# A change to a kernel

A Trainium2 kernel in raw Bass. Each change is traced through the code before it is run; then its result is given, and at the end why.

## The inputs

From the reference program:

~~~python
D_MODEL = 2048
BATCH = 1
SEQ = 256
DEPTH = 2
HEAD_DIM = 128
ATTN_WIDTH = D_MODEL // 2
N_Q_HEADS = ATTN_WIDTH // HEAD_DIM
N_KV_HEADS = max(1, N_Q_HEADS // 4)
GQA_GROUP = N_Q_HEADS // N_KV_HEADS
KV_WIDTH = N_KV_HEADS * HEAD_DIM
WINDOW = 128
BLOCK = 128
GMLP_WIDTH = D_MODEL - ATTN_WIDTH
GMLP_HEAD_DIM = 128
N_GMLP_HEADS = GMLP_WIDTH // GMLP_HEAD_DIM
CHUNK = 128
IN_WIDTH = ATTN_WIDTH + 2 * KV_WIDTH + 2 * GMLP_WIDTH
D_FF = 5632
CONV_WIDTH = 3
ROPE_THETA = 10000.0
EPS = 1e-6
MASK_VALUE = -1e30
DEPTH_2 = 1
CTX_LEN = 256
GRID_W = 64
N_MOD = 6
D_MIX = D_MODEL
HY_W = D_MIX // 2
HY_GROUPS = 8
HY_ORDER = 2
HY_PROJ = (HY_ORDER + 1) * HY_W
HY_CONV = 3
HY_POS_EMB = 33
HY_FILT_H = 64
HY_TARGET = 1e-2
HY_FAST = 0.3
HY_SLOW = 1.5
SSD_W = D_MIX - HY_W
SSD_HEADDIM = 64
SSD_HEADS = SSD_W // SSD_HEADDIM
SSD_GROUPS = 2
SSD_HPG = SSD_HEADS // SSD_GROUPS
SSD_STATE = 128
SSD_CONV = 3
SSD_CHUNK = 128
SSD_XBC = SSD_W + 2 * SSD_GROUPS * SSD_STATE
def setup_inputs(seed=0):
    out = dict(first_inputs(seed))
    for name, value in second_inputs(seed + 1).items():
        if name != "x":
            out[name + "_2"] = value
    return out
def setup_inputs(seed=0):
    import zlib
    import numpy as np
    out = dict(_drawn_inputs(seed))
    spreads = {}
    factors = {'norm1_g': 3.058,
     'q_norm_g': 8.0,
     'k_norm_g': 8.0,
     'sink': 8.0,
     'sgu_ln_g': 8.0,
     'sgu_ln_b': 8.0,
     'b_s': 7.067,
     'attn_out_g': 5.664,
     'sgu_out_g': 5.943,
     'norm2_g': 5.311,
     'conv_b': 8.0,
     'ctx_2': 6.403,
     'c_ctx_2': 8.0,
     'norm1_w_2': 11.172,
     'hy_conv_b_2': 37.171,
     'filt_freq_2': 2.672,
     'hy_norm_w_2': 56.856,
     'ssd_conv_b_2': 64.0,
     'ssd_d_2': 64.0,
     'ssd_norm_w_2': 56.0,
     'norm2_w_2': 11.215}
    for name, (base, spread) in spreads.items():
        noise = np.random.default_rng([zlib.crc32(name.encode()), seed]).standard_normal(out[name].shape)
        drawn = base * np.exp(spread * noise) if base else spread * noise
        out[name] = jnp.asarray(drawn.astype(out[name].dtype))
    for name, factor in factors.items():
        out[name] = (out[name] * factor).astype(out[name].dtype)
    return out
~~~

## The kernel

This version passes the check below. Parts that the changes do not touch are left out, as marked.

~~~python
import math
import numpy as np
D, TOK, TT, P = 2048, 256, 2, 128
KT = D // P
CH = 512
NS = 4
HD, NQ, NKV = 128, 8, 2
DFF = 5632
FT = DFF // P
NPAIR = DFF // CH
EPS = 1e-6
HYW = SSW = 1024
HY_EMB, HY_HID = 33, 64
NH, PH = 16, 64
SEG = 64
DFF2 = 8192
def shape_constants():
# ... lines 18 to 43 left out
    for name, m in (("dft", [np.cos(ang), np.sin(ang)]), ("idft", [np.cos(ang).T / TOK, np.sin(ang).T / TOK])):
        c[name] = np.stack([v.astype(f32).reshape(TT, P, TOK).transpose(1, 0, 2) for v in m], 1).copy()
    return c
def program(nc, t, out):
    import concourse.bass as bass
    from concourse import mybir
    F32, F32R = mybir.dt.float32, mybir.dt.float32r
    ALU, ACT = mybir.AluOpType, mybir.ActivationFunctionType
    X_AXIS = mybir.AxisListType.X
    ds = bass.ds
    base = [(nc.sbuf_base + 31) // 32 * 32]
    def sb(name, shape, dtype=F32, at=None):
        size = 4 * int(np.prod(shape[1:]))
        if at is None:
            at = base[0]
            base[0] = at + (size + 31) // 32 * 32
        return nc.alloc_sbuf_tensor_at(name, shape, dtype, offset=at), at
    def sbt(name, shape, dtype=F32, at=None):
        return sb(name, shape, dtype, at)[0]
    x_sb = sbt("x_sb", [P, TT, D])
    raw, lo, hi, at_raw, at_hi = [], [], [], [], []
    for s in range(NS):
        r, at = sb(f"w_raw{s}", [P, 4, CH])
        raw.append(r)
        at_raw.append(at)
        lo.append(sbt(f"w_lo{s}", [P, 4, CH], F32R, at))
        r, at = sb(f"w_hi{s}", [P, 4, CH], F32R)
        hi.append(r)
        at_hi.append(at)
    ident = sbt("ident_sb", [P, P])
    cos, at_cos = sb("cos_sb", [P, TT, 64])
    sin = sbt("sin_sb", [P, TT, 2, 64])
    band, at_band = sb("band_sb", [P, TT, TOK])
    one = sbt("one", [P, 1])
    table, at_table = sb("table", [P, 408])
    staged = sbt("staged", [P, 5, P])
    mod = sbt("mod", [P, 96, 2])
    b_ada = sbt("b_ada_sb", [P, 96])
    silu_c = sbt("silu_c", [P, 2, KT])
    st = lambda n, k: sbt(n, [P, k])
    x_parts, x_ss, x_rstd = sbt("x_parts", [P, TT, 4]), st("x_ss", TT), st("x_rstd", TT)
    nhalf = st("nhalf", 16)
    head_ss, head_rstd = st("head_ss", 20), st("head_rstd", 20)
    q_rstd = [head_rstd[:, 12 * g:12 * g + 8].rearrange("p (t h) -> p t h", t=TT) for g in range(2)]
    k_rstd = head_rstd[:, 8:12].rearrange("p (t h) -> p t h", t=TT)
    sink = st("sink_sb", NQ)
    row_max, neg_max, sink_less = (sbt(n, [P, 2, TT, 4]) for n in ("row_max", "neg_max", "sink_less"))
    sums, sink_exp, r_den = (sbt(n, [P, 2, TT, 4]) for n in ("sums", "sink_exp", "r_den"))
    ln_stats = sbt("ln_stats", [P, TT, 2, 6])
    ln_mv = sbt("ln_mv", [P, TT, 2])
    ln_var, ln_rstd = st("ln_var", TT), st("ln_rstd", TT)
    half_ss = sbt("half_ss", [P, 2, TT, 2])
    half_sum = sbt("half_sum", [P, 2, TT])
    half_rstd = sbt("half_rstd", [P, 2, TT])
    table2 = sbt("table2", [P, 192])
    scale2 = sbt("scale2", [P, 3, KT])
    c_parts, c_ss, c_rstd = sbt("c_parts", [P, TT, 4]), st("c_ss", TT), st("c_rstd", TT)
    dt_b = sbt("dt_b", [P, 32], at=at_band + 1280)
    a_log = sbt("a_log", [P, 32], at=at_band + 1408)
    d_res = sbt("d_res", [P, NH], at=at_band + 1792)
# ... lines 104 to 111 stand in the diff
        nonlocal a
        r = sbt(name, shape, dtype, a)
        a += 4 * int(np.prod(shape[1:]))
        return r
    at_qk = a
    qk = ar("qk", [P, TT, 10, HD])
    attn = sbt("attn", [P, TT, 1024], at=at_qk)
    v_sb = ar("v_sb", [P, TT, NKV * HD])
    at_gv = a
    gv = ar("gv", [P, TT, 1024])
    gu = ar("gu", [P, TT, 1024])
    at_rope = a
    rope_c = ar("rope_c", [P, 2, TT, 2, 64])
    rope_s = ar("rope_s", [P, 2, TT, 2, 64])
    at_roped = a
    roped = ar("roped", [P, TT, 10, HD])
    at_qkT = a
    qkT = ar("qkT", [P, 10, TOK])
    gated = sbt("gated", [P, TT, 1024], at=at_qkT)
    at_s0 = a
    s0 = ar("scores0", [P, TT, 4, TOK])
    scores = [s0, sbt("scores1", [P, TT, 4, TOK], at=at_roped)]
    squares = sbt("squares", [P, TT, 4, HD], at=at_s0)
    ws_raw = sbt("ws_raw", [P, 8, P], at=at_s0)
    gqk = sbt("gqk", [P, 2, 2, 64], at=at_s0 + 6144)
    at_pT = a
    pT = ar("pT", [P, TT, 4, TT, P])
    rope_t = sbt("rope_t", [P, 2, TT, 4, 64], at=at_pT)
    at_ln = a
    ln_g = ar("ln_g", [P, 1024])
    ln_b = ar("ln_b", [P, 1024])
    wsT = ar("wsT", [P, 8, P])
    assert a <= U + 88 * KB
    junk_first = sbt("junk_first", [P, CH], at=at_roped)
    junk_attn = sbt("junk_attn", [P, CH], at=at_rope)
    junk_o = sbt("junk_o", [P, CH], at=at_ln + 4096)
    junk_down = [sbt("junk_down0", [P, CH], at=U + 110 * KB), sbt("junk_down1", [P, CH], at=U + 32 * KB)]
    n1_h = [sbt("n1_h0", [P, 12, TOK], F32R, U + 88 * KB), sbt("n1_h1", [P, 4, TOK], F32R, U)]
    n1_l = [sbt("n1_l0", [P, 12, TOK], F32R, U + 100 * KB), sbt("n1_l1", [P, 4, TOK], F32R, U + 4 * KB)]
    mix_h = [sbt("mix_h0", [P, 8, TOK], F32R, at_s0), sbt("mix_h1", [P, 8, TOK], F32R, U + 88 * KB)]
    mix_l = [sbt("mix_l0", [P, 8, TOK], F32R, at_pT), sbt("mix_l1", [P, 8, TOK], F32R, U + 96 * KB)]
    def n1_high(kt):
        return n1_h[kt // 12][:, kt % 12]
    def n1_low(kt):
        return n1_l[kt // 12][:, kt % 12]
    def mix_high(kt):
        return mix_h[kt // 8][:, kt % 8]
    def mix_low_(kt):
        return mix_l[kt // 8][:, kt % 8]
    def n2_high(kt):
        return in_h[:, kt]
    def n2_low(kt):
        return in_l[:, kt]
    ah = sbt("ah", [P, FT, TOK], F32R, at=U)
    a = U + 4 * FT * TOK
    at_a = a
    act = ar("act", [P, FT, TOK])
    al = sbt("al", [P, FT, TOK], F32R, at=at_a)
    y = [ar(f"y{i}", [P, TT, CH]) for i in range(2)]
    cv = [ar(f"conv{i}", [P, 4, TOK]) for i in range(2)]
    a = U + 112 * KB
    at_sum0 = a
    at_junk2 = a + 4 * CH
# ... lines 175 to 181 stand in the diff
    diag = sbt("diag", [P, TT, P], at=at(88))
    x_n = sbt("x_n", [P, TT, D], at=at(88))
    ctx_first = sbt("ctx_first", [P, TT, D], at=at_gv)
    ada_sum = [sbt("ada_sum0", [P, CH], at=at_sum0), sbt("ada_sum1", [P, CH], at=at_junk2)]
    cond_rows = sbt("cond_rows", [P, 2, P], at=at_sum0)
    ada_last = [sbt(f"ada_last{i}", [P, CH], at=at(60 + 2 * i)) for i in range(2)]
    ctx_sb = sbt("ctx_sb", [P, TT, D], at=at(88))
    yB = [sbt(f"yB{i}", [P, TT, CH], at=at(32 + 4 * i)) for i in range(2)]
    cvB = [sbt(f"cvB{i}", [P, 4, TOK], at=at(40 + 4 * i)) for i in range(2)]
    yC = [sbt(f"yC{i}", [P, TT, CH], at=at(32 + 4 * i)) for i in range(2)]
    cvC = [sbt(f"cvC{i}", [P, 4, TOK], at=at(40 + 4 * i)) for i in range(2)]
    hy = [sbt(f"hy{i}", [P, TT, HYW], at=at(64 + 8 * i)) for i in range(3)]
    xs = [sbt(f"xs_{n}", [P, TT, SSW], at=at(88 + 8 * i)) for i, n in enumerate(("x", "ctx"))]
    zg = sbt("zg", [P, TT, SSW], at=at(96))
    states = sbt("states", [P, 2, SSW], at=at(104))
    bcT = sbt("bcT", [P, 4, TOK], at=at(48))
    b_ctx = sbt("b_ctx", [P, TT, TOK], at=at(52))
    dtn = [sbt(f"dt_{n}", [P, 4, 32], at=at(54 + i / 2)) for i, n in enumerate(
        ("raw", "abs", "exp", "w", "w2", "series", "relu", "dt", "da", "cum", "wc"))]
    dt_raw, dt_abs, dt_exp, dt_w, dt_w2, dt_q, dt_relu, dt_v, dt_da, dt_cum, dt_wc = dtn
    dt_T = sbt("dt_T", [32, 2, TOK], at=at(48))
    xw = [sbt(f"xw{i}", [P, TT, SSW], at=at(72 + 8 * i)) for i in range(2)]
    xdt = [sbt(f"xdt{i}", [P, TT, SSW], at=at(32 + 8 * i)) for i in range(2)]
    off_t = [sbt(f"off_t{i}", [P, CH], at=at(60 + 2 * i)) for i in range(2)]
    dlh = [sbt(f"dlh{i}", [P, 2, 3 * P], at=at(3 * i)) for i in range(2)]
    decays = [sbt(f"decays{i}", [P, 2, 3 * P], at=at(6 + 3 * i)) for i in range(2)]
    cbm = sbt("cbm", [P, 2, 2, 3 * P], at=at(12))
    FC = 256
    flt_h0, flt_q, flt_sum, flt_dif = (sbt(n, [P, TT, FC], at=at(80 + 2 * i)) for i, n in enumerate(("flt_h0", "flt_q", "flt_sum", "flt_dif")))
    flt_decay = sbt("flt_decay", [P, TT, FC], at=at(104))
    flt_w = sbt("flt_w", [HY_HID, 2, FC], at=at(106))
    flt_b = [sbt(f"flt_b{i}", [P, FC], at=at((108, 111)[i])) for i in range(2)]
    flt_r = sbt("flt_r", [P, FC], at=at(110))
    Yf = [[sbt(f"Yf{c}{i}", [P, TT, CH], at=at(32 + 8 * c + 4 * i)) for i in range(2)] for c in range(2)]
    Yt = [sbt(f"Yt{i}", [P, TT, CH], at=at(48 + 4 * i)) for i in range(2)]
    hy_sq = sbt("hy_sq", [P, TT, HYW], at=at(0))
    feats = sbt("feats_sb", [HY_EMB, TOK], at=at(104))
    hdn_a, hdn_n = sbt("hdn_a", [HY_HID, TOK], at=at(105)), sbt("hdn_n", [HY_HID, TOK], at=at(106))
    hdn = [sbt("hdn0", [HY_HID, TOK], at=at(107)), sbt("hdn1", [HY_HID, TOK], at=at(109))]
    g_rows = [sbt(f"g_rows{i}", [P, D], at=at(104)) for i in range(2)]
    g_diags = [sbt(f"g_diag{i}", [P, 4, P], at=(at_junk2, at_sum0)[i]) for i in range(2)]
    g_diag = g_diags[0]
    hid_h = sbt("hid_h", [P, KT, TOK], F32R, at(32))
    hid_l = sbt("hid_l", [P, KT, TOK], F32R, at(48))
    n2_f = sbt("n2_f", [P, KT, TOK], at=at(32))
    y2 = [sbt(f"y2_{i}", [P, TT, CH], at=at(88 + 4 * i)) for i in range(2)]
    res_t = [sbt(f"res_t{i}", [P, TT, CH], at=at(80 + 4 * i)) for i in range(2)]
    f_norm = sbt("f_norm", [P, D], at=at(64))
    x_g = sbt("x_g", [P, TT, 3 * CH], at=at(0))
    y_sum = [sbt(f"y_sum{i}", [P, TT, CH], at=at((96, 100, 72, 76)[i])) for i in range(4)]
    junk2 = sbt("junk2", [P, CH], at=at_junk2)
    fdft = sbt("fdft_sb", [P, 2, TT, P], at=at_junk2)
    masks = sbt("masks_sb", [P, 5, P], at=at_cos)
    fw1 = sbt("fw1", [HY_EMB, HY_HID], at=at_band + 1024)
# ... lines 236 to 266 left out
    idft_in, fnorm_in, x_up = sem("idft_in"), sem("fnorm_in"), sem("x_up")
    dft_in, flt_in, flt_taps, k_made, k_stored, k_in = (sem(n) for n in ("dft_in", "flt_in", "flt_taps", "k_made", "k_stored", "k_in0"))
    k_in = [k_in, sem("k_in1")]
    mt_used, y_done = sem("mt_used"), sem("y_done")
# ... lines 271 to 351 left out
    def product_place(l, stage, c, n):
        return place(PRODUCT_AT[l, stage, c, n])
    def later_place(l, stage, c, n, ahead):
        count, last = {"in": (4, 7), "o": (16, 1), "dn": (DN, 4)}[stage]
        c, n = c + (n + ahead) // count, (n + ahead) % count
        if c == last:
            l, stage, c = {"in": (l, "o", 0), "o": (l, "up", 0), "dn": (l + 1, "in", 0)}[stage]
        return product_place(l, stage, c, n)
    def up_place(off, rb, what):
        pos = off + (UP_ORDER.index(what) if what in UP_ORDER else UP_L + UP_ORDER.index(f"p{int(what[1:]) - 8}"))
        return pos % NS, rb + pos // NS
    def val(engine, v):
        return v if isinstance(v, int) else engine.snap(v)
    def up_iterations(engine, l, pair):
        pair(0, None, UP_AT[l] % NS, UP_AT[l] // NS + 1, l * ADA_LAYER + ADA_SINGLE // 4, 2, None)
        at0 = UP_AT[l] + UP_L
        with engine.Fori(0, (NPAIR - 1) // 2) as jj:
            j = engine.snap(jj * 2 + 1)
            rb = engine.snap(jj * (2 * UP_L // NS) + (at0 // NS + 1))
            i = engine.snap(jj + (l * ADA_LAYER + ADA_UP // 4))
            pair(j, engine.snap(jj * 2), at0 % NS, rb, i, 0, engine.snap(jj + (l * ADA_LAYER + ADA_UP // 4 - 1)))
            pair(engine.snap(jj * 2 + 2), j, at0 % NS + UP_L, rb, i, 2, None)
    def rows(w, r0, n, c0, width=CH):
        return w[ds(r0, n * P), ds(c0, width)].rearrange("(k p) n -> p k n", p=P)
    w_in2 = t["w_in"].rearrange("l r n -> (l r) n")
    w_o2 = t["w_o"].rearrange("l r n -> (l r) n")
    w_up2 = t["w_up"].rearrange("l r n -> (l r) n")
    w_dn2 = t["w_down"].rearrange("l r n -> (l r) n")
    w_ada2 = t["w_ada_2"][0]
    def layer_rows(name, l, n):
        return t[name][ds(l, 1)].rearrange("o (r p) -> (o r) p", p=P)
    W_X, W_H, W_Z = 3 * HYW, 0, 3 * HYW + SSW + 512 + 32
    CHUNKS = [(W_X, 24, CH), (W_X + CH, 28, CH), (W_X + 2 * CH, 32, 256), (W_X + 3 * CH, None, 32)]
    CHUNKS += [(W_H + c * CH, 4 * c, 0) for c in range(6)] + [(W_Z + c * CH, None, 0) for c in range(2)]
    DT = 3
    SHARED = 4
    FIRST = [0, 4, 8, 12] + [13 + 5 * c for c in range(8)]
    OUT0 = FIRST[-1] + 5
    OUT = [(0, 2), (0, 3), (1, 2), (1, 3), (0, 0), (0, 1), (1, 0), (1, 1)] + [(c, k) for c in (2, 3) for k in range(4)]
    OUT_FIRST = [min(n for n in range(16) if OUT[n][0] == c) for c in range(4)]
    OUT_LAST = [max(n for n in range(16) if OUT[n][0] == c) for c in range(4)]
    MLP0 = OUT0 + 16
    MLP_ORDER = []
    for n in range(32):
        MLP_ORDER.append(f"p{n}")
        if n % 6 == 2 and n < 24:
            MLP_ORDER.append(f"a{n // 6}")
    MLP_L = len(MLP_ORDER)
    MLP_ADA = {6 * k + 1 + h: (k, h) for k in range(4) for h in range(2)}
    MLP_TOTAL, MLP_MOD, MLP_DIAG, MLP_SPREAD, MLP_ROWS = 22, 23, 24, 25, 26
    assert MLP_L % NS == 0
    def mlp_at(what):
        return MLP0 + MLP_ORDER.index(what)
    def mlp_product(n):
# ... lines 406 to 412 stand in the diff
    def pieces_of(j):
        return [(FIRST[j] + i, q) for i, q in enumerate([0] if j == DT else range(4) if j < SHARED else (0, 1, None, 2, 3))]
    def ring(n, q=0):
        return n % NS, q * (MLP_L // NS) + (R2 + n // NS)
    def numbered(names, first):
        return {n: (i % 2, first + i // 2) for i, n in enumerate(names)}
    HY_CH = range(SHARED, SHARED + 6)
    conv_jobs = [(n, s) for n in range(3) for s in "xc"] + [(n, "x") for n in HY_CH]
    tiles_of = lambda job: 2 if job == (2, "c") else 4
    def back_units(job):
        return 0 if job == (2, "x") else 1 if job == (2, "c") else 2
    FLT_A = [-4, -1, 2, 4, 6, 8, 10, 12]
    FLT_B = [-3, 0, 3, 5, 7, 9, 11, 13]
    order = ["tab", "tab2", "f1", "f2"] + [("ctx", i) for i in range(8)]
    order += [("nm", 0)] + [("x", i) for i in range(6)] + [("nm", 1), ("x", 6), ("x", 7), ("nm", 2)]
    NM_AHEAD = {("F", 0, "c"): 3, ("B", 0, "c"): 4, ("F", 1, "c"): 5, ("B", 1, "c"): 6, ("F", 2, "x"): 7}
    for n in list(range(3)) + list(HY_CH):
        streams = "xc" if n < 3 else "x"
        for way, units in (("F", lambda s: tiles_of((n, s)) // 2), ("B", lambda s: back_units((n, s)))):
            for s in streams:
                if (way, n, s) in NM_AHEAD:
                    order.append(("nm", NM_AHEAD[way, n, s]))
                order += [(way, n, s, u) for u in range(units(s))]
    order += [("E", h, d) for h in range(NH) for d in range(2)]
    order += [("g", i) for i in range(4)]
    order += [("z", 1, i) for i in range(TT)] + [("ssd", i) for i in range(4)] + [("z", 2, i) for i in range(TT)]
    order += [("hy", i) for i in range(4)] + [("n2", i) for i in range(8)]
    UNITS = numbered(order, UL + 2)
    assert len(order) % 2 == 0
    MLP_U = UL + 2 + len(order) // 2
    uses = [[], []]
    for n in range(SHARED):
        uses[0].append(("in", n, "c"))
        uses[1].append(("in", n, "x"))
    for n in range(SHARED, 12):
        uses[n % 2].append(("in", n, "x"))
    for g in range(2):
        uses[g].append(("y", g))
    Z_PAIRS = [(0, 1), (2, 0), (1, 2), (0, 1)]
    for z, pairs in enumerate(Z_PAIRS):
        for m, p in enumerate(pairs):
            if p < 2:
                uses[p].append(("Z", z, m))
    for c in range(4):
        uses[c % 2].append(("out", c))
    USES = {u: (p, counts[p] + i) for p in range(2) for i, u in enumerate(uses[p])}
    MLP_A = [counts[p] + len(uses[p]) for p in range(2)]
    side_uses = [[], []]
    for b in range(2):
        for s in range(8):
            side_uses[b] += [("h", s), ("dft", s)]
        side_uses[b] += (["cum"], ["dt"])[b] + [("state", d) for d in range(2)] + ([("ada", ADA_BLOCK), ("ada", ADA_BLOCK + 1)], [])[b] + ["CB"] + [("off", g, i) for g in range(2) for i in range(TT)]
        side_uses[b] += [("conv", o, c) for o in range(2) for c in range(2)]
        side_uses[b] += (["root"], [])[b]
# ... lines 467 to 496 left out
    def _(sp):
# ... lines 498 to 590 left out
                        ada_load(n)
        def piece2(n, src):
            s, r = ring(n)
            piece(src, s, r)
        for k in range(2):
            piece2(k, rows(w_in_b, k * CH, 4, CHUNKS[0][0]))
        sp.dma_start(dt_b[:], t["dt_bias_2"].rearrange("o d h -> o (d h)").to_broadcast([P, 32])).then_inc(params2, 16)
        sp.dma_start(a_log[:], t["a_log_2"].rearrange("o d h -> o (d h)").to_broadcast([P, 32])).then_inc(params2, 16)
        sp.dma_start(d_res[:], t["ssd_d_2"].to_broadcast([P, NH])).then_inc(params2, 16)
        def filter_load(s):
            o, ch = s // 4, slice(s % 4 * FC, (s % 4 + 1) * FC)
            sp.wait_ge(flt_taps, s)
            w3 = t["filt_w3_2"][0].rearrange("k (o d n) -> k o d n", o=2, d=2)
            sp.dma_start(flt_w[:], w3[:, o, :, ch]).then_inc(flt_in, 16)
            sp.dma_start(flt_decay[:], t["decay"][:, :, ch]).then_inc(flt_in, 16)
            sp.dma_start(flt_b[s % 2][:], t["hy_bias_2"][:, o, ch].to_broadcast([P, FC])).then_inc(flt_in, 16)
        def filter_store(s):
            sp.wait_ge(k_made, s + 1)
            sp.dma_start(k_store[s, :, 0], flt_sum[:]).then_inc(k_stored, 16)
            sp.dma_start(k_store[s, :, 1], flt_dif[:]).then_inc(k_stored, 16)
        def filter_moves(n):
            for s in range(8):
                if n == max(3, FLT_A[s] + 5) and s < 7:
                    filter_load(s + 1)
                if n == max(3, FLT_B[s] + 5):
                    filter_store(s)
        sp.wait_ge(sin_s, 2)
        filter_load(0)
        for j, (col, _, _) in enumerate(CHUNKS):
            if j == DT:
                s, r = ring(FIRST[j])
                for h in range(2):
                    sp.wait_ge(w_free[s][h], r)
                    sp.dma_start(dt_view(raw[s], h), w_in_b[h * D // 2:(h + 1) * D // 2, col:col + 32].rearrange("(k p) n -> p k n", p=P)).then_inc(w_loaded[s][h], 16)
                filter_moves(FIRST[j])
                continue
            for n, s in pieces_of(j):
                if n < 2:
                    continue
                if s is None:
                    i, k = ADA2[n]
                    piece2(n, rows(w_ada2, k * CH, 4, i * CH))
                else:
                    piece2(n, rows(w_in_b, s * CH, 4, col))
                filter_moves(n)
        def out_piece(n):
            c, k = OUT[n]
            piece2(OUT0 + n, rows(w_out_b, k * CH, 4, c * CH))
        for n in range(2):
            out_piece(n)
        for n in (2, 3):
            for h in range(2):
                sp.wait_ge(w_free[ring(OUT0 + n)[0]][h], ring(OUT0 + n)[1])
        sp.wait_ge(k_stored, 16 * 16)
        for o in range(2):
# ... lines 646 to 653 stand in the diff
            out_piece(n)
            if n == 8:
                sp.dma_start(f_norm[:], t["final_norm_w_2"].rearrange("(o n) -> o n", o=1).to_broadcast([P, D])).then_inc(fnorm_in, 16)
        with sp.Fori(0, 4) as q:
            r = sp.snap(q * (MLP_L // NS) + R2)
            for m, what in enumerate(MLP_ORDER):
                n = int(what[1:])
                c, k = n // NS % 4, n % NS
                if what[0] == "a":
                    src = rows(w_ada2, n * CH, 4, q * CH + ADA_GATE * CH)
                elif n < 16:
                    src = rows(w1_b, k * CH, 4, q * D + c * CH)
                else:
                    src = rows(w2_b, q * D + k * CH, 4, c * CH)
                piece(src, (MLP0 + m) % NS, r + (MLP0 + m) // NS)
        for i, c in ((0, 3), (0, 0), (0, 1), (0, 2), (1, 3), (1, 2)):
            sp.wait_ge(*(((final_a, c + 1) if i == 0 and c < 3 else (final_s, (1 if i == 0 else 5 - c)))))
            src = x_sb[:, i, c * CH:(c + 1) * CH] if c == 3 else x_g[:, i, c * CH:(c + 1) * CH]
            sp.dma_start(out[0, i * P:(i + 1) * P, c * CH:(c + 1) * CH], src).then_inc(stored, 16)
        sp.wait_ge(stored, 16 * 8)
    @block.gpsimd
    def _(pool):
        def root(k, dst, src, width):
            pool.wait_ge(stat, k)
            nc.gpsimd.tensor_tensor(dst, src, nhalf[:, 0:width], ALU.pow).then_inc(rstd, 1)
        nc.gpsimd.memset(nhalf[:], -0.5)
        nc.gpsimd.memset(one[:], 1.0)
        pool.drain()
        pool.sem_inc(one_s, 1)
        for l in range(2):
            s8 = l * 8
            root(s8 + 1, x_rstd[:], x_ss[:], TT)
            root(s8 + 2, head_rstd[:, 8:12], head_ss[:, 8:12], 4)
            root(s8 + 3, head_rstd[:, 0:8], head_ss[:, 0:8], 8)
            root(s8 + 4, head_rstd[:, 12:20], head_ss[:, 12:20], 8)
            root(s8 + 5, ln_rstd[:], ln_var[:], TT)
            root(s8 + 6, half_rstd[:, 0], half_sum[:, 0], TT)
            root(s8 + 7, half_rstd[:, 1], half_sum[:, 1], TT)
            root(s8 + 8, x_rstd[:], x_ss[:], TT)
        root(17, c_rstd[:], c_ss[:], TT)
        root(18, x_rstd[:], x_ss[:], TT)
        root(19, rstd2[:, 0, 0:4], ss2[:, 0, 0:4], 4)
        root(20, rstd2[:, 1], ss2[:, 1], 16)
        root(21, x_rstd[:], x_ss[:], TT)
        for i in range(TT):
            root(22 + i, x_rstd[:, i:i + 1], x_ss[:, i:i + 1], 1)
    @block.scalar
    def _(act_):
        def split_hi(s, r, n=4):
            for h in range(2):
                ks = slice(2 * h, min(2 * h + 2, n))
                act_.wait_ge(w_loaded[s][h], r * 16)
                nc.scalar.activation(hi[s][:, ks], raw[s][:, ks], ACT.Copy).then_inc(w_hi[s][h], 1)
        def gained_hi(l, u0, n, col, dst):
            for i in range(n // 2):
# ... lines 709 to 953 left out
        def split_hi2(n, q=0):
            s, r = ring(n, q)
            for h in range(2):
                act_.wait_ge(w_loaded[s][h], r * 16)
                v = (lambda w: dt_view(w, h)) if n == FIRST[DT] else lambda w: w[:, 2 * h:2 * h + 2]
                nc.scalar.activation(v(hi[s]), v(raw[s]), ACT.Copy).then_inc(w_hi[s][h], 1)
# ... lines 960 to 985 left out
        whole_features([("x", i) for i in range(8)], in_f, in_h)
        for j in range(12):
# ... lines 988 to 1027 left out
            for st_ in ("xc" if j < SHARED else "x"):
                p, k = USES["in", j, st_]
                for i in range(TT):
# ... lines 1031 to 1033 left out
                    else:
                        cols = 256 if (j, st_) == (2, "c") else CH
                        a = nc.scalar.activation(conv_buffers(j, st_)[0][:, i, 0:cols], acc[p][i][:, 0:cols], ACT.Copy)
                a.then_inc(acc_free[p], 1)
        for g in range(2):
            with act_.Fori(0, 4) as hp:
                for m in range(2):
                    h = act_.snap(hp * 2 + (8 * g + m))
                    for d in range(2):
                        b, k = UNITS["E", 0, d]
                        if d == 0:
                            act_.wait_ge(mt_used, h + 1)
# ... lines 1046 to 1064 left out
        for name, kt0, col in (("ssd", 8, V_SSD), ("hy", 0, V_HY)):
# ... lines 1066 to 1068 left out
            for i in range(4):
                b, k = UNITS[name, i]
                act_.wait_ge(t_full[b], k)
                for f in range(2):
                    kt = 2 * i + f
                    a = nc.scalar.activation(in_h[:, kt0 + kt], tb[b][:, f * TOK:(f + 1) * TOK], ACT.Copy, scale=table2[:, col + kt:col + kt + 1])
# ... lines 1075 to 1095 left out
        for i in range(8):
            act_.wait_ge(n2_s, i + 1)
            for kt in (2 * i, 2 * i + 1):
                a = nc.scalar.activation(in_h[:, kt], n2_f[:, kt], ACT.Identity, bias=mod[:, 48 + kt, 0:1])
            a.then_inc(part2_hi, 1)
        def hidden(q, last):
            kq = q * 4 if last else act_.snap(q * 4)
            for n in range(32):
                if not (last and n >= 30):
                    s, r = ring(mlp_product(n + 2), q)
                    for h in range(2):
                        act_.wait_ge(w_loaded[s][h], r * 16)
                        nc.scalar.activation(hi[s][:, 2 * h:2 * h + 2], raw[s][:, 2 * h:2 * h + 2], ACT.Copy).then_inc(w_hi[s][h], 1)
# ... lines 1109 to 1140 left out
    def _(dve):
        def split_lo(s, r, n=4):
            for h in range(2):
                ks = slice(2 * h, min(2 * h + 2, n))
                dve.wait_ge(w_hi[s][h], r)
                nc.vector.tensor_tensor(lo[s][:, ks], raw[s][:, ks], hi[s][:, ks].bitcast(F32), ALU.subtract).then_inc(w_lo[s][h], 1)
# ... lines 1147 to 1163 left out
        def modulate(i, both):
            dve.wait_ge(ada_post, i + 1)
            if both:
# ... lines 1167 to 1203 left out
        def block_scales(which):
# ... lines 1205 to 1207 left out
            for m in which:
                kt, c, v = ((16, 0, V_N1), (16, 1, V_N1), (64, 0, V_N2))[m]
                nc.vector.scalar_tensor_tensor(scale2[:, m], mod[:, kt:kt + KT, c], 1.0, table2[:, v:v + KT], ALU.add, ALU.mult)
# ... lines 1211 to 1525 left out
        def split_lo2(n):
            s, r = ring(n)
            for h in range(2):
                dve.wait_ge(w_hi[s][h], r)
                v = (lambda w: dt_view(w, h)) if n == FIRST[DT] else lambda w: w[:, 2 * h:2 * h + 2]
                nc.vector.tensor_tensor(v(lo[s]), v(raw[s]), v(hi[s]).bitcast(F32), ALU.subtract).then_inc(w_lo[s][h], 1)
# ... lines 1532 to 1592 left out
        def per_head(x):
            return x.unsqueeze(3).to_broadcast([P, TT, NH, PH])
# ... lines 1595 to 1641 left out
        for i in range(8):
# ... lines 1643 to 1647 left out
            nc.vector.tensor_tensor(in_l[:, two], in_f[:, two], in_h[:, two].bitcast(F32), ALU.subtract).then_inc(part2_lo, 1)
        dve.sem_inc(mt_used, 2)
# ... lines 1650 to 1652 left out
        for j in range(12):
            for n, s in pieces_of(j):
# ... lines 1655 to 1685 left out
                if (j, s) == (SHARED + 1, 3):
# ... lines 1687 to 1689 left out
                    for d in range(2):
                        nc.vector.tensor_tensor(by_head(xw[d]), by_head(xs[1]), per_head(dt_wc[:, 0:2, d * NH:(d + 1) * NH]), ALU.mult).then_inc(xw_s, 1)
                if (j, s) == (11, 1):
                    b, k = UNITS["B", 9, "x", 1]
                    dve.wait_ge(t_free[b], k + 1)
                    for d in range(2):
                        nc.vector.tensor_tensor(by_head(xdt[d]), by_head(xs[0]), per_head(dt_v[:, 0:2, d * NH:(d + 1) * NH]), ALU.mult)
                    nc.vector.tensor_tensor(by_head(xs[0]), by_head(xs[0]),
                                            d_res[:].unsqueeze(1).to_broadcast([P, TT, NH]).unsqueeze(3).to_broadcast([P, TT, NH, PH]), ALU.mult)
# ... lines 1699 to 1712 left out
        def head_steps(h, m):
            step = lambda i, d: dt_da[:, i, ds(h + d * NH, 1)]
# ... lines 1715 to 1724 left out
        for g in range(2):
# ... lines 1726 to 1731 left out
            if g == 1:
                head_steps(NH - 1, 1)
                head_products(NH - 2, g, 0)
                head_products(NH - 1, g, 1)
        for g in range(2):
            for i in range(TT):
                ch = slice(g * CH, (g + 1) * CH)
                for d in range(2):
                    dve.wait_ge(side_full[d], SIDE[d]["off", g, i] + 1)
                    nc.vector.tensor_tensor(off_t[d][:].rearrange("p (h w) -> p h w", w=PH), side[d][:].rearrange("p (h w) -> p h w", w=PH),
                                            dt_cum[:, i, d * NH + 8 * g:d * NH + 8 * g + 8].unsqueeze(2).to_broadcast([P, 8, PH]), ALU.mult).then_inc(side_free[d], 1)
# ... lines 1743 to 1746 left out
                dve.wait_ge(y_done, g + 1)
# ... lines 1748 to 1779 left out
        def mix_low(m):
            name, kt0, col = (("ssd", 8, V_SSD), ("hy", 0, V_HY))[m]
            for i in range(4):
                b, _ = UNITS[name, i]
                dve.wait_ge(part2_hi, 16 + 4 * m + i + 1)
                for f in range(2):
                    kt = 2 * i + f
                    a = nc.vector.scalar_tensor_tensor(in_l[:, kt0 + kt], tb[b][:, f * TOK:(f + 1) * TOK], table2[:, col + kt:col + kt + 1],
                                                       in_h[:, kt0 + kt].bitcast(F32), ALU.mult, ALU.subtract)
# ... lines 1789 to 1816 left out
        def gated_add(g, p, c, banks, free):
            ch = slice(c * CH, (c + 1) * CH)
            for i in range(TT):
                a = nc.vector.tensor_tensor(res_t[p][:, i], banks[i][:], g_rows[g][:, ch], ALU.mult)
# ... lines 1821 to 1833 left out
        def block_n2_low(i):
            dve.wait_ge(part2_hi, 24 + i + 1)
            for kt in (2 * i, 2 * i + 1):
                a = nc.vector.scalar_tensor_tensor(in_l[:, kt], n2_f[:, kt], mod[:, 48 + kt, 0:1], in_h[:, kt].bitcast(F32), ALU.add, ALU.subtract)
# ... lines 1838 to 1848 left out
        def hidden(q, last):
            hq = 8 * q if last else dve.snap(q * 8)
            for n in range(32):
                if not (last and n >= 30):
                    s, r = ring(mlp_product(n + 2), q)
                    for h in range(2):
                        ks = slice(2 * h, 2 * h + 2)
                        dve.wait_ge(w_hi[s][h], r)
                        nc.vector.tensor_tensor(lo[s][:, ks], raw[s][:, ks], hi[s][:, ks].bitcast(F32), ALU.subtract).then_inc(w_lo[s][h], 1)
# ... lines 1858 to 1864 left out
                if n % NS == 3:
# ... lines 1866 to 1869 left out
                    if n >= 16:
                        banks, free = sum_banks[SUM_AT[c]], sum_free[SUM_AT[c]]
                        if last and c < 3:
                            gated_add(1, p, c, banks, free)
                        elif last:
                            continue
                        else:
                            for i in range(TT):
                                a = nc.vector.tensor_tensor(y_sum[c][:, i], y_sum[c][:, i], banks[i][:], ALU.add)
# ... lines 1879 to 1930 left out
    def _(pe):
        def product(p, s, r, high, low, k0, first, final):
            for k in range(4):
# ... lines 1934 to 1936 left out
                for i in range(TT):
                    tok = slice(i * P, (i + 1) * P)
                    nc.tensor.matmul(acc[p][i][:], high(kt)[:, tok], hi[s][:, k], start=(kt == first), stop=False)
                    nc.tensor.matmul(acc[p][i][:], high(kt)[:, tok], lo[s][:, k], start=False, stop=False)
                    last = nc.tensor.matmul(acc[p][i][:], low(kt)[:, tok], hi[s][:, k], start=False, stop=(kt == final))
                if k % 2 == 1:
                    last.then_inc(w_free[s][k // 2], 1)
        def ada_total(i, both):
            pe.wait_ge(ada_mod, i + 1)
            pe.wait_ge(ada_sums, i + 1)
            n = 2 if both else 1
# ... lines 1948 to 1992 left out
        for l in range(2):
# ... lines 1994 to 2041 left out
            for c in range(7):
                p = take_acc("in", c)
                for s in range(NS):
                    if c == 0:
                        chunk_ready(l, U_N1, s)
                    product(p, *product_place(l, "in", c, s), n1_high, n1_low, 4 * s, 0, KT - 1)
# ... lines 2048 to 2093 left out
            for n, (c, k) in enumerate(O_SEQ):
# ... lines 2095 to 2100 left out
                product(ACC[l, "o", c][0], *product_place(l, "o", 0, n), mix_high, mix_low_, 4 * k, 0, KT - 1)
# ... lines 2102 to 2120 left out
            def up_pair(j, before, off, rb, i, q0, total):
                def up_product(n):
                    product((vp, gp)[n // 4], *up_place(off, rb, f"p{n}"), n2_high, n2_low, 4 * (n % 4), 0, KT - 1)
# ... lines 2124 to 2145 left out
                    if c == 0:
                        pe.wait_ge(al_s, l * DN + i + 1)
                    k = DN_KT[i] if c == 0 else i
                    first, final = (4 * DN_KT[0], 4 * DN_KT[-1] + 3) if c == 0 else (0, FT - 1)
                    product(p, *product_place(l, "dn", c, i), lambda kt: ah[:, kt], lambda kt: al[:, kt], 4 * k, first, final)
                    if (c, i) == (0, 0):
                        turn_chunk(NPAIR - 1, 1)
                    if (c, i) == (1, 1):
                        if l == 0:
                            turn_tables(1)
                        else:
                            pe.wait_ge(staged2, 16 * 12)
                            turn2("tab", [staged[:, 0]])
                            turn2("tab2", [staged[:, 1]])
                    if l == 0 and c > 0 and i == 2:
                        added("dn", c - 1)
                        turn_x(1, U_N1, c - 1)
                    if (l, c) == (1, 2) and i in (3, 6):
                        b = fill(f"f{i // 3}")
                        if i == 3:
                            pe.wait_ge(filt_in, 16 * 7)
                            last = nc.tensor.matmul(tb[b][0:HY_HID, 0:TOK], fw1[:], feats[:], start=True, stop=True)
                        else:
                            pe.wait_ge(sin_s, 1)
                            last = nc.tensor.matmul(tb[b][0:HY_HID, 0:TOK], fw2[:], hdn[0][:], start=True, stop=True)
                        last.then_inc(t_full[b], 1)
                    if (c, i) in DN_TOTAL:
                        total = l * ADA_LAYER + DN_TOTAL[c, i]
                        ada_total(total, total < ADA_BOTH)
                    if l == 1 and c == 3 and 6 <= i <= 9:
                        pe.wait_ge(ctx_n, 2)
                        for u in (2 * (i - 6), 2 * (i - 6) + 1):
                            turn2(("ctx", u), [ctx_sb[:, j, kt * P:(kt + 1) * P] for kt in (2 * u, 2 * u + 1) for j in range(TT)])
        def product2(n, k0, streams, q=0, first=0, final=KT - 1, frees=True):
            s, r = ring(n, q)
            for h in range(2):
                pe.wait_ge(w_lo[s][h], r)
                wh, wl = hi[s][:, 2 * h:2 * h + 2], lo[s][:, 2 * h:2 * h + 2]
                for banks, h_, l_, cols in streams:
                    for k in range(2):
                        kt = k0 + 2 * h + k
                        for i in range(TT):
                            tok = slice(i * P, (i + 1) * P)
                            o = banks[i][:, 0:cols]
                            nc.tensor.matmul(o, h_[:, kt, tok], wh[:, k, 0:cols], start=(kt == first), stop=False)
                            nc.tensor.matmul(o, h_[:, kt, tok], wl[:, k, 0:cols], start=False, stop=False)
                            last = nc.tensor.matmul(o, l_[:, kt, tok], wh[:, k, 0:cols], start=False, stop=(kt == final))
                if frees:
                    last.then_inc(w_free[s][h], 1)
        def product_features(n, k0, banks, q):
            s, r = ring(n, q)
            for k in range(4):
                kt, h = k0 + k, k // 2
                if k % 2 == 0:
# ... lines 2200 to 2213 stand in the diff
            s, r = ring(n)
            for h in range(2):
                pe.wait_ge(w_lo[s][h], r)
                wh, wl = dt_view(hi[s], h), dt_view(lo[s], h)
                for banks, h_, l_, done in streams:
                    o = banks[0][0:32, 0:TOK]
                    for k in range(KT // 2):
                        kt = KT // 2 * h + k
                        nc.tensor.matmul(o, wh[:, k], h_[:, kt], start=(kt == 0), stop=False)
                        nc.tensor.matmul(o, wl[:, k], h_[:, kt], start=False, stop=False)
                        last = nc.tensor.matmul(o, wh[:, k], l_[:, kt], start=False, stop=(kt == KT - 1))
                    if done is not None and h == 1:
                        last.then_inc(done, 1)
                last.then_inc(w_free[s][h], 1)
        def turn_dt():
            for s in "xc":
                read(("in", DT, s))
            o = fill_side(1, "dt")
            for m in range(2):
                for i in range(TT):
                    at_ = 32 * (2 * m + i)
                    last = nc.tensor.transpose(o[:, at_:at_ + 32], dt_T[:, m, i * P:(i + 1) * P], ident[0:32, 0:32])
            last.then_inc(side_full[1], 1)
        def take(use):
            p, k = USES[use]
            pe.wait_ge(acc_free[p], k)
            return p
        def read(use):
            p, k = USES[use]
            pe.wait_ge(acc_free[p], k + 1)
        def emptied(u):
            b, k = UNITS[u]
            pe.wait_ge(t_free[b], k + 1)
        def fill_side(b, use):
            k = SIDE[b][use]
            if k > 0:
                pe.wait_ge(side_free[b], k)
            return side[b]
        def turn_x2(u):
            pe.wait_ge(xn_ready, 2)
            turn2(("x", u), [x_n[:, j, kt * P:(kt + 1) * P] for kt in (2 * u, 2 * u + 1) for j in range(TT)])
        def forward(n, s):
            read(("in", n, s))
            y_ = conv_buffers(n, s)[0]
            for u in range(tiles_of((n, s)) // 2):
                turn2(("F", n, s, u), [y_[:, i, f * P:(f + 1) * P] for f in (2 * u, 2 * u + 1) for i in range(TT)])
        def backward(n, s):
            cv_ = conv_buffers(n, s)[1]
            for u in range(tiles_of((n, s)) // 2):
                emptied(("F", n, s, u))
            if (n, s) == (2, "c"):
                turn2(("B", n, s, 0), [cv_[:, f, i * P:(i + 1) * P] for i in range(TT) for f in range(2)])
            else:
                for i in range(TT):
                    turn2(("B", n, s, i), [cv_[:, f, i * P:(i + 1) * P] for f in range(4)])
        LE, GT, ONES, LT, GE = range(5)
        def running_sums():
            o = fill_side(0, "cum")
            pe.wait_ge(da_s, 1)
            for m in range(2):
                near = ((LE, GE), (GT, LT))[m]
                for i in range(TT):
                    for d in range(2):
                        at_ = 64 * m + 32 * i + NH * d
                        other = (i == 1) == ((m == 0) == (d == 0))
                        col = lambda k: dt_da[:, 2 * m + k, d * NH:(d + 1) * NH]
                        last = nc.tensor.matmul(o[:, at_:at_ + NH], masks[:, near[d]], col(i), start=True, stop=not other)
                        if other:
                            last = nc.tensor.matmul(o[:, at_:at_ + NH], masks[:, ONES], col(1 - i), start=False, stop=True)
# ... lines 2283 to 2321 left out
        for j in range(12):
            cols = CHUNKS[j][2]
            streams = [(acc[take(("in", j, "x"))], in_h, in_l, 32 if j == DT else CH)]
            if j < SHARED:
                streams.append((acc[take(("in", j, "c"))], hc_h, hc_l, cols))
# ... lines 2327 to 2371 left out
        def head_sums(h, m):
            pe.wait_ge(dlh_s, h + 1)
            for d in range(2):
# ... lines 2375 to 2377 left out
                own = ((0, 0), (2 * P, P)) if d == 0 else ((P, 0), (2 * P, 2 * P))
                across = P if d == 0 else 0
                for at_, l0 in own:
# ... lines 2381 to 2385 left out
        def head_outputs(h, g, m, at_):
# ... lines 2387 to 2392 left out
            last.then_inc(mt_used, 1)
        head_sums(0, 0)
        for g in range(2):
# ... lines 2396 to 2401 left out
            if g == 1:
                head_sums(NH - 1, 1)
                head_outputs(NH - 2, g, 0, 6 * PH)
                head_outputs(NH - 1, g, 1, 7 * PH)
            nc.tensor.sem_inc(y_done, 1)
# ... lines 2407 to 2433 left out
        def inverse(z):
            o, c = z // 2, z % 2
            pe.wait_ge(yf_s, z + 1)
            for i in range(TT):
                o_ = fill_side(i, ("conv", o, c))
                for m in range(2):
                    for ft in range(TT):
                        last = nc.tensor.matmul(o_[:], idft[:, m, ft, i * P:(i + 1) * P], Yf[c][m][:, ft], start=(m + ft == 0), stop=(m + ft == 2))
# ... lines 2442 to 2454 left out
        pe.wait_ge(idft_in, 16)
# ... lines 2456 to 2467 left out
        for n, (c, k) in enumerate(OUT):
# ... lines 2469 to 2476 left out
            product2(OUT0 + n, 4 * k, [(acc[c % 2], in_h, in_l, CH)], 0, 4 * OUT[OUT_FIRST[c]][1], 4 * OUT[OUT_LAST[c]][1] + 3)
# ... lines 2478 to 2487 left out
        def last_rows(banks):
            for i in range(TT):
                tok = slice(i * P, (i + 1) * P)
                for n in (30, 31):
                    s, r = ring(mlp_product(n), 3)
                    for k in range(4):
# ... lines 2494 to 2496 left out
                        nc.tensor.matmul(banks[i][:], hid_h[:, kt, tok], hi[s][:, k], start=False, stop=False)
                        nc.tensor.matmul(banks[i][:], hid_h[:, kt, tok], lo[s][:, k], start=False, stop=False)
                        last = nc.tensor.matmul(banks[i][:], hid_l[:, kt, tok], hi[s][:, k], start=False, stop=(kt == KT - 1))
# ... lines 2500 to 2564 left out
~~~

## The check

Each version is built for the chip and then run in the instruction-level simulator with its race detector on. The run must end, and the outputs must be finite and agree with the reference within bounds. A version can fail by a data race, a semaphore race, a deadlock, NaN or inf, wrong values, a read of memory that it has not written, or a refusal by the build. The simulator fills memory that was never written with NaN and refuses most reads of bytes that still belong to an earlier tile.

## Change 1, to the kernel above

~~~diff
--- before.py
+++ after.py
@@ -104,8 +104,8 @@
     filt = sbt("filt", [HY_HID, 3])
     not_first = st("not_first_sb", 1)
     ss2, rstd2 = sbt("ss2", [P, 2, 16]), sbt("rstd2", [P, 2, 16])
-    in_hl, U = sb("in_hl", [P, 2, KT, TOK], F32R)
-    in_h, in_l = in_hl[:, 0], in_hl[:, 1]
+    in_hl, U = sb("in_hl", [P, KT, 2, TOK], F32R)
+    in_h, in_l = in_hl[:, :, 0], in_hl[:, :, 1]
     KB = 1024
     a = U + 8 * KB
     def ar(name, shape, dtype=F32):
@@ -175,7 +175,7 @@
     a += 8 * CH
     assert a <= nc.sbuf_usable_end, (a, nc.sbuf_usable_end)
     at = lambda kb: U + int(kb * 1024)
-    in_f = sbt("in_f", [P, KT, TOK], at=at(16))
+    in_f = sbt("in_f", [P, KT, TOK], at=at(32))
     hc_h = sbt("hc_h", [P, KT, TOK], F32R, at(64))
     hc_f = sbt("hc_f", [P, KT, TOK], at=at(48))
     hc_l = sbt("hc_l", [P, KT, TOK], F32R, at(48))
@@ -406,7 +406,7 @@
         return mlp_at(f"p{n}") if n < 32 else MLP_L + mlp_at(f"p{n - 32}")
     s_hyb, s_fw = (OUT0 + 2) % NS, (OUT0 + 3) % NS
     K = [[sbt(f"K{o}{i}", [P, TT, HYW], at=(at_raw, at_hi)[i][(s_hyb, s_fw)[o]]) for i in range(2)] for o in range(2)]
-    idft = sbt("idft_sb", [P, 2, TT, TOK], at=at(18))
+    idft = sbt("idft_sb", [P, 2, TT, TOK], at=at(8))
     k_store = nc.dram_tensor("k_store", (8, P, 2, TT, FC), F32, kind="Internal").ap()
     R2 = RING1 // NS + 1
     ADA2 = {FIRST[j] + 2: (ADA_BLOCK + (j - SHARED) // 4, (j - SHARED) % 4) for j in range(SHARED, 12)}
@@ -646,8 +646,8 @@
             for m in range(2):
                 for q in range(4):
                     sp.dma_start(K[o][m][:, :, q * FC:(q + 1) * FC], k_store[4 * o + q, :, m]).then_inc(k_in[o], 16)
-            if o == 0:
-                sp.dma_start(idft[:], t["idft"]).then_inc(idft_in, 16)
+        sp.wait_ge(y_done, 2)
+        sp.dma_start(idft[:], t["idft"]).then_inc(idft_in, 16)
         for n in range(2, 16):
             if n < 4:
                 sp.wait_ge(yf_s, 2 * n - 2)
@@ -2200,14 +2200,13 @@
                     pe.wait_ge(w_lo[s][h], r)
                 for f in range(4):
                     cols = slice(f * P, (f + 1) * P)
-                    both = banks[f][:].rearrange("p (a n) -> p a n", a=2)
-                    own = banks[f][:, 0:TOK]
+                    pair, own = in_hl[:, kt].rearrange("p a n -> p (a n)"), banks[f][:, 0:TOK]
                     if kt < KT - 1:
-                        nc.tensor.matmul(both, hi[s][:, k, cols], in_hl[:, :, kt], start=(kt == 0), stop=False)
-                        last = nc.tensor.matmul(own, lo[s][:, k, cols], in_hl[:, 0, kt], start=False, stop=False)
+                        nc.tensor.matmul(banks[f][:], hi[s][:, k, cols], pair, start=(kt == 0), stop=False)
+                        last = nc.tensor.matmul(own, lo[s][:, k, cols], in_h[:, kt], start=False, stop=False)
                     else:
-                        nc.tensor.matmul(own, lo[s][:, k, cols], in_hl[:, 0, kt], start=False, stop=False)
-                        last = nc.tensor.matmul(both, hi[s][:, k, cols], in_hl[:, :, kt], start=False, stop=True)
+                        nc.tensor.matmul(own, lo[s][:, k, cols], in_h[:, kt], start=False, stop=False)
+                        last = nc.tensor.matmul(banks[f][:], hi[s][:, k, cols], pair, start=False, stop=True)
                 if k % 2 == 1:
                     last.then_inc(w_free[s][h], 1)
         def product_dt(n, streams):
~~~

### Trace

1. Hunks in order.
- H1: `in_hl` goes from [P, 2, KT, TOK] to [P, KT, 2, TOK]; same 32 KiB at U. `in_h[:, kt]` moves from U + kt KiB to U + 2kt KiB; `in_l[:, kt]` from U + (16+kt) KiB to U + (2kt+1) KiB.
- H2: `in_f` (16 KiB) moves from at(16), the old `in_l`, to at(32)..at(48).
- H3: `idft` (2·2·256·4 = 4 KiB) moves from at(18)..at(22) to at(8)..at(12).
- H4: the `idft` load moves behind all K loads and gains `sp.wait_ge(y_done, 2)`.
- H5: `product_features` reads `in_hl[:, kt]` flattened to 512 columns and writes `banks[f][:]`.

2. H5, legality and values. `in_hl[:, kt]` is [P, 2, 256], contiguous, so "p (a n)" merges. The moving operand has 512 float32r columns in SBUF; the output is 512 fp32. The Trainium skill, "PSUM — Partial Sum Buffer", limits one matmul output to one bank of 512 fp32: it fits. Columns 0..255 get hi·in_h, columns 256..511 hi·in_l, as with `both`. At kt=0 `start=True` covers the whole bank, then `own` adds lo·in_h; at kt=7 both add; at kt=15 `own` goes first and the full matmul has `stop=True`. `in_h[:, kt]` equals the old `in_hl[:, 0, kt]`. The `w_free` increments are untouched. Arithmetic is the same.

3. H1, views. `h_[:, kt, tok]` in `product2` and `h_[:, kt]` in `product_dt` index [P, KT, TOK] with a kt step of 512 elements; the last dimension stays contiguous. `in_l[:, two]` is a two-run pattern, legal on VectorE. Every printed user goes by name, so values follow the new layout. Only the overlays on U..U+32 KiB can change.

4. H1, first stage: `n2_high` and `n2_low` use `in_h`, `in_l`. Before, both together covered at(0..32); after, the same bytes. Overlaid: `n1_h1`, `n1_l1` at(0..8), `qk`/`attn` at(8..18), `v_sb` at(18..20), `gv` at(20..28), `gu` at(28..36), and later `ah` at(0..44). Chunk kt 0..3 now spans at(0..8) instead of at(0..4) plus at(16..20). Does an early chunk hit a live tile? The n2 features follow the "o" products, which consume `mix_h`/`mix_l` made from `attn` and `gated`; those tiles are consumed by then. `ah` is written over the region in both layouts; its waits are left out. No printed line shows an order tied to a particular kt.

5. H2: who lives at(32..48) while `in_f` is live? `in_f` is written in `whole_features([("x", i) ...], in_f, in_h)` on ScalarE and read by `tensor_tensor(in_l[:, two], in_f[:, two], in_h[:, two]...)` on VectorE. The same bytes hold `yB`/`yC` at(32..40), `cvB`/`cvC` at(40..48), `xdt`, `junk_down1` at(32..34) and `ah` kt 32..43.
- Against `ah`: `ah` is read by the last "dn" products on the tensor engine; the x units come from `turn_x2` after `xn_ready`, and ScalarE reads them after `t_full`. The old `in_f` at(16..32) also lay in `ah`, under that same chain, which covers all kt since matmuls complete in order.
- Against `yB`: ScalarE writes `conv_buffers(j, st_)[0][:, i, 0:cols]` after `acc` is full for j=0. That product reads `in_l` for kt 0..15, so it needs all eight VectorE subtractions (`part2_lo`), which are the last reads of `in_f`. The chain is VectorE read → `part2_lo` → product → ScalarE write. For the "c" stream, ScalarE's write waits for `w_free`, which at j=0 only the x matmuls increment (the context pass has `frees=False`), so it follows the x matmuls of kt 14, 15. The signal lines are left out, but for the x stream the data dependence closes it.
- Against `cvB`: written after `forward`, which has `read(("in", n, s))`; later still.
- Against `junk_down1`: its writer is left out; it belongs to the down stage, which precedes `x_n`.
- `hc_f` begins at at(48), where `in_f` ends: no overlap.
The subtraction is now out of place, with no overlap between `in_l` and `in_f`.

6. H3 and H4: `idft` at(8..12). Overlays: `decays0` at(6..9), `decays1` at(9..12), `hy_sq` at(0..8), `cbm` at(12..18) (2·2·384·4 = 6 KiB), `dlh` at(0..6). So `idft` lands on both `decays` tiles, touching neither `hy_sq` nor `cbm`. Is the DMA ordered behind the last readers of `decays`? `y_done` is incremented by `nc.tensor.sem_inc(y_done, 1)` once per g, reaching 2 after `head_outputs(NH - 1, g, 1, 7 * PH)`. The same skill page warns that a sequencer-only increment can fire while an earlier matmul is in flight. The page counts sem ops as sequencer-only, and `y_done` is raised by `sem_inc`. VectorE already relies on it: `dve.wait_ge(y_done, g + 1)` precedes its use of the y accumulators. Whether `head_outputs` reads `decays` directly is in lines left out. If it waits on a VectorE product of the last head, ScalarE and VectorE accesses to `decays` are ordered before the increment in either case. This stays the open risk, of modest size.

7. Deadlock from the new wait. SP has issued `out_piece(0)`, `out_piece(1)` and 16 K loads before it. The head loops use no ring piece; FIRST[-1] = 48, OUT0 = 53, and pieces up to 54 are issued. `y_done` needs nothing SP issues later. `pe.wait_ge(idft_in, 16)` comes after the second increment. SP's next waits, `yf_s` ≥ 2 and 4, follow anyway. `idft_in` has one DMA; `y_done` ≥ 2 is its final value, met by exactly both increments. No cycle and no ambiguous wait.

8. `idft` against the mix features. ScalarE writes `in_h[:, kt0 + kt]`, "ssd" with kt0 = 8, "hy" with kt0 = 0. New layout: ssd fills at(16..32), hy fills at(0..16). `idft` at(8..12) is kt 4, 5, high and low, a hy chunk. The hy features derive from all four `inverse(z)`, pass through tensor-engine turns and `t_full`, so every `idft` read precedes the write of kt 4, 5. The unit order puts ("hy", i) after ("z", 2, i). The ssd writes avoid `idft` entirely; at(18) would have been kt 9, which explains the move.

9. Remaining overlays. Ssd chunk kt 8 covers at(16..18), part of `cbm`; before, `in_h` kt 12..15 covered at(12..16), also `cbm`, and kt 8..11 `decays`. The ssd features depend on `y_done`, after the heads. Hy features at(0..8) overwrite `hy_sq` in both layouts for the ScalarE side; `in_l` kt 0..3 now lands there too, written on VectorE after `dve.wait_ge(part2_hi, 16 + 4 * m + i + 1)`, hence after the root, which itself follows the last read of `hy_sq`. `x_g` at(0..12) is written after `gated_add` for the same columns, so after the banks of their down products of q=3 are full, behind the last `product_features`. `n2_f` at(32) and `hid_h` are unmoved. No space grows.

10. Weighing. H5 and the views keep the values. H2 is closed by the `part2_lo` chain. The riskiest new access is the `idft` DMA over `decays0`/`decays1`, closed by `sp.wait_ge(y_done, 2)`, with the hy chain closing its later overwrite. If something fails, a data race there or on `in_f` at(32) ranks first; none is shown by the printed lines. The forecast is a pass.

Verdict before the run: it passes the check (chance of passing: 76 in 100).

### Result

The version failed with a data race.

~~~text
RaceCondition: Single-core race (core 0)
WRITE(idft_sb_246) without proper synchronization with prior op READ(decays0_195) which is PE instruction #11374, but this WRITE is only synchronized with PE instructions through #11368. The current op is SDMA packets on HWDGE queue of SP (qSPDynamicHW) engines 0,1,2,3,4,5,6,7,8,9,10,11,12,13,14,15 (#1074 on engine 0).
Prior Instruction I-19891 :  PE Matmult out=[dt.float32@acc11_set+384:[[512, 128], [1, 64]]] in=[dt.float32@xdt1_190_set+1920:[[2048, 128], [1, 64]], dt.float32@decays0_195_set+512:[[768, 128], [1, 128]]] start_tensor_calc=False stop_tensor_calc=True tile_size=(128, 128) tile_position=(0, 0)  update:S[mt_used]++1
Current Instruction I-2051 :  SP DMACopy wait:S[y_done]>=2 out=[dt.float32@idft_sb_246_set:[[1024, 128], [1, 1024]]] in=[dt.float32@in_idft_set:[[1024, 128], [1, 1024]]] queue=qSPDynamicHW mode=Copy oob_is_err=True cce_op=AluOpType.bypass single_packet=False ant_dge_precooked=True  update:S[idft_in]+=16
~~~

## Trying a fix

Step 6 found this: `nc.tensor.sem_inc(y_done, 1)` vouches only for PE #11368, while matmul #11374 still reads `decays0`. A repair needs completion of every head's matmuls; `mt_used`, updated on the matmul itself, supplies it at 2 + 16 = 18.

~~~diff
--- before.py
+++ after.py
@@ -647,5 +647,5 @@
                 for q in range(4):
                     sp.dma_start(K[o][m][:, :, q * FC:(q + 1) * FC], k_store[4 * o + q, :, m]).then_inc(k_in[o], 16)
-        sp.wait_ge(y_done, 2)
+        sp.wait_ge(mt_used, NH + 2)
         sp.dma_start(idft[:], t["idft"]).then_inc(idft_in, 16)
         for n in range(2, 16):
~~~

`dve.sem_inc(mt_used, 2)` and one matmul increment per head make 18, reached only when head 15's last output matmul is done; matmuls finish in order, so both `decays` tiles have been read before the DMA writes. The count agrees with ScalarE's `mt_used` ≥ h + 1 before reusing a tile. A left-out increment of `mt_used` or a later overlay race in the new layout is the remaining risk, a small one. Chance of passing: 87 in 100.

The patched version passed the check.

The run confirms that the `decays0` race is gone and the outputs agree; it was not run on a chip. Step 6 had found only the overlap and the warning; the two instruction numbers come from the message. The patch cures the fault, since `mt_used` is incremented on matmuls. That 18 is the final count rests partly on the left-out head loops, as the forecast allowed for. The layout change is kept; the `idft` load is still ordered behind the head stage, as change 1 intended.

## Why change 1 failed

The rule comes from the Trainium skill, "PSUM — Partial Sum Buffer": an increment that the sequencer executes waits only for the dispatch of earlier matmuls, and completion is signalled by an increment attached to the matmul itself. Before the change `idft` sat at at(18)..at(22), clear of `decays0`, `decays1` and `cbm`. On a chip the same early increment could let the load overwrite `decays0` or `decays1` under a running matmul; whether DMA latency hides it is not run.

The trace in hindsight. Step 6 found the overlap and cited the warning, then judged the risk "of modest size" because "VectorE already relies on it: `dve.wait_ge(y_done, g + 1)`". That assumed a wait in passing code proves that `y_done` signals completion. That VectorE wait is reached only after `dve.wait_ge(side_full[d], ...)`, likely a completion signal of later matmuls, though the lines that issue those matmuls are left out; SP has no such wait.

The same step's "If it waits on a VectorE product of the last head" orders ScalarE and VectorE accesses, but not the tensor engine's last reads of `decays`. The printed contrast was enough to distrust `y_done` as the guard: `last.then_inc(mt_used, 1)` is attached to a matmul, a few lines above the bare `nc.tensor.sem_inc(y_done, 1)`.

Step 10's "closed by `sp.wait_ge(y_done, 2)`" is therefore false, and with it the forecast of a pass; the same step did rank a data race there first if anything failed. Step 5's list of tiles under `in_f` is incomplete: it omits, for one, `al`, which starts at at(44). No second fault showed; the patched version keeps `in_f` at at(32).

To carry over. When a write, by a DMA or by an engine, is moved onto bytes that matmuls may still read, check that the semaphore guarding it is incremented on the last reading matmul or a later one, on a drain after them, or by work that itself waited for such a signal; a standalone `sem_inc` on the tensor engine does not by itself signal completion, even where another engine already waits on it.
